# A change to a kernel

A Trainium2 kernel in raw Bass. Each change is traced through the code before it is run; then its result is given, and at the end why.

## The inputs

From the reference program:

~~~python
D_MODEL = 1024
BATCH = 1
SEQ = 256
DEPTH = 2
N_A = DEPTH // 2
N_B = DEPTH - N_A
N_EVEN = (DEPTH + 1) // 2
N_ODD = DEPTH // 2
SSM_GROUP = 16
N_GROUPS = D_MODEL // SSM_GROUP
SSM_STATE = 64
SSM_CHUNK = 128
DT_MIN = 1e-3
DT_MAX = 1e-1
N_HEADS = 8
HEAD_DIM = D_MODEL // N_HEADS
MOBA_BLOCK = 256
MOBA_TOPK = 3
QUERY_CHUNK = 16
ROPE_THETA = 500000.0
ROT_DIM = HEAD_DIM // 4
D_FF_DENSE = 2816
N_EXPERTS = 8
MOE_TOPK = 2
D_FF_EXPERT = 3584
MOE_ROWS = 256
NORM_EPS = 1e-6
NEG_INF = -1e30
kernel_name = "yoco_s5_moba_moe_hybrid"
_drawn_inputs = setup_inputs
def setup_inputs(seed: int = 0) -> dict:
    key = jax.random.key(seed)
    ks = jax.random.split(key, 24)
    f32 = jnp.float32
    D, G, P, Q = D_MODEL, N_GROUPS, SSM_STATE, SSM_GROUP
    HD = N_HEADS * HEAD_DIM
    nrm = lambda k, shape, s: jax.random.normal(k, shape, f32) * s
    x = jax.random.normal(ks[0], (BATCH, SEQ, D), f32)
    offset = jax.random.randint(ks[1], (BATCH, 1), 0, 4096, dtype=jnp.int32)
    positions = offset + jnp.arange(SEQ, dtype=jnp.int32)[None, :]
    norms = 1.0 + nrm(ks[2], (DEPTH, 4, D), 0.02)
    s5_lam_re = -0.5 + nrm(ks[3], (N_A, G, P), 0.01)
    s5_lam_im = math.pi * jnp.arange(P, dtype=f32)[None, None, :] + nrm(ks[4], (N_A, G, P), 0.01)
    s5_log_dt = jax.random.uniform(ks[5], (N_A, G), f32, math.log(DT_MIN), math.log(DT_MAX))
    s5_b_re = nrm(ks[6], (N_A, G, P, Q), (2 * Q) ** -0.5)
    s5_b_im = nrm(ks[7], (N_A, G, P, Q), (2 * Q) ** -0.5)
    s5_c_re = nrm(ks[8], (N_A, G, Q, P), 0.5)
    s5_c_im = nrm(ks[9], (N_A, G, Q, P), 0.5)
    s5_d = nrm(ks[10], (N_A, D), 0.5)
    s5_w_glu = nrm(ks[11], (N_A, D, 2 * D), D ** -0.5)
    kv_norm = 1.0 + nrm(ks[12], (D,), 0.02)
    w_kv = nrm(ks[13], (D, 2 * HD), D ** -0.5)
    w_q = nrm(ks[14], (N_B, D, HD), D ** -0.5)
    w_o = nrm(ks[15], (N_B, HD, D), HD ** -0.5)
    ffn_w1 = nrm(ks[16], (N_EVEN, D, D_FF_DENSE), D ** -0.5)
    ffn_w3 = nrm(ks[17], (N_EVEN, D, D_FF_DENSE), D ** -0.5)
    ffn_w2 = nrm(ks[18], (N_EVEN, D_FF_DENSE, D), D_FF_DENSE ** -0.5)
    moe_router = nrm(ks[19], (N_ODD, D, N_EXPERTS), D ** -0.5)
    moe_bias = nrm(ks[20], (N_ODD, N_EXPERTS), 0.01)
    moe_w1 = nrm(ks[21], (N_ODD, N_EXPERTS, D, D_FF_EXPERT), D ** -0.5)
    moe_w3 = nrm(ks[22], (N_ODD, N_EXPERTS, D, D_FF_EXPERT), D ** -0.5)
    moe_w2 = nrm(ks[23], (N_ODD, N_EXPERTS, D_FF_EXPERT, D), D_FF_EXPERT ** -0.5)
    return {"x": x, "positions": positions, "norms": norms,
            "s5_lam_re": s5_lam_re, "s5_lam_im": s5_lam_im, "s5_log_dt": s5_log_dt,
            "s5_b_re": s5_b_re, "s5_b_im": s5_b_im, "s5_c_re": s5_c_re, "s5_c_im": s5_c_im,
            "s5_d": s5_d, "s5_w_glu": s5_w_glu,
            "kv_norm": kv_norm, "w_kv": w_kv, "w_q": w_q, "w_o": w_o,
            "ffn_w1": ffn_w1, "ffn_w3": ffn_w3, "ffn_w2": ffn_w2,
            "moe_router": moe_router, "moe_bias": moe_bias,
            "moe_w1": moe_w1, "moe_w3": moe_w3, "moe_w2": moe_w2}
def setup_inputs(seed=0):
    import zlib
    import numpy as np
    out = dict(_drawn_inputs(seed))
    spreads = {}
    factors = {}
    for name, (base, spread) in spreads.items():
        noise = np.random.default_rng([zlib.crc32(name.encode()), seed]).standard_normal(out[name].shape)
        drawn = base * np.exp(spread * noise) if base else spread * noise
        out[name] = __import__('jax').numpy.asarray(drawn.astype(out[name].dtype))
    for name, factor in factors.items():
        out[name] = (out[name] * factor).astype(out[name].dtype)
    return out
~~~

## The kernel

This version passes the check below. Parts that the changes do not touch are left out, as marked.

~~~python
from contextlib import ExitStack
import numpy as np
import concourse.bass as bass
from concourse import mybir
F32 = mybir.dt.float32
F32R = mybir.dt.float32r
I32 = mybir.dt.int32
ALU = mybir.AluOpType
ACT = mybir.ActivationFunctionType
AX_X = mybir.AxisListType.X
P = 128
D = 1024
S = 256
NT = S // P
KT = D // P
G, NSTATE, CH = 64, 64, 16
STEP = 8
NC = S // STEP
GB = 8
NB = G // GB
GQ = G // 4
HEADS, DH, ROT = 8, 128, 32
HALF = ROT // 2
FD = 2816
E, FE = 8, 3584
BK = 512
# ... lines 27 to 49 left out
SPLIT = 3
# ... lines 51 to 68 left out
FFN_ORDER = swiglu_pieces(FULL + 1, True)
ORDER = swiglu_pieces(UNITS, False)
GLU0 = 0
FFN0 = GLU0 + len(GLU_ORDER)
KV0 = FFN0 + len(FFN_ORDER)
# ... lines 74 to 83 left out
        self.eng, self.sem, self.n, self.extra = eng, sem, 0, 0
# ... lines 85 to 99 left out
def trunk(nc, a, out, until="all"):
    ctx = ExitStack()
    with ctx:
        def sb(name, shape, dt=F32):
            return ctx.enter_context(nc.sbuf_tensor(name, shape, dt))
        sems = {}
        def sem(name):
            if name not in sems:
                sems[name] = ctx.enter_context(nc.semaphore(name))
            return sems[name]
        x = sb("x", [P, NT, D])
        xn = sb("xn", [P, NT, D])
# ... lines 112 to 115 left out
        tri = sb("tri", [P, P])
        ones = sb("ones", [P, P])
# ... lines 118 to 120 left out
        gcol = sb("gcol", [P, 8, KT])
        kvcol = sb("kvcol", [P, KT])
# ... lines 123 to 128 stand in the diff
        rt = sb("rt", [P, 9, NT, E])
        rs = sb("rs", [P, 8, NT])
        slot = sb("slot", [P, NT, E + 1])
        wgt = sb("wgt", [P, NT, E + 1])
        count = sb("count", [P, E + 1], I32)
        posi = sb("posi", [P, NT], I32)
        posf = sb("posf", [P, NT])
        freq = sb("freq", [P, HALF])
        rope_sin = sb("rope_sin", [P, NT * HALF])
        rope_cos = sb("rope_cos", [P, NT * HALF])
        rope_tmp = sb("rope_tmp", [P, NT * HALF])
        small = sb("small", [P, 14, G])
        with nc.sbuf_tensor("s5_ring", [P, 28672], F32) as ring, nc.sbuf_tensor("s5_work", [P, 15900], F32) as work:
# ... lines 142 to 149 left out
        mix_at = sb("mix", [P, NT * D])
        late = sb("late", [P, 7900])
        ps = ctx.enter_context(nc.psum_tensor("ps", [P, 8, BK], F32))
# ... lines 153 to 161 left out
        mix = view(mix_at, 0, NT, D)
# ... lines 163 to 184 left out
        ytile = view(work, 10304, STEP, GQ, CH)
        xT = [t[:].rearrange("p (k s) -> p k s", s=S) for t in (xT_hi, xT_lo)]
        hidT = [hidT_hi, hidT_lo]
        tmpT = view(late, 2048, KT, S)
# ... lines 189 to 204 left out
        def bcast_last(ap, n):
            return ap.rearrange("p (k o) -> p k o", o=1).broadcast_to([P, ap.shape[1], n])
        def bcast_mid(ap, n):
            return ap.rearrange("p (o k) -> p o k", o=1).broadcast_to([P, n, ap.shape[1]])
# ... lines 209 to 226 left out
        class Splitter:
            def __init__(self, make, at, end):
                self.make, self.at, self.end = make, at, end
            def upto(self, n):
                for k in range(self.at, min(n, self.end)):
                    self.make(k, 0)
                self.at = max(self.at, min(n, self.end))
# ... lines 234 to 237 left out
        ffn, attn, moe = stop >= 1, stop >= 2, stop >= 3
        END = [FFN0, KV0, MOE0, MOE0 + SPLIT][stop]
        block = ctx.enter_context(nc.Block())
        @block.sync
        def _(sp):
# ... lines 243 to 249 left out
            sp.dma_start(posi[:], a["positions"]).then_inc(sem("pos_in"), 16)
# ... lines 251 to 254 left out
            sp.dma_start(gcol[:], a["norm_cols"]).then_inc(sem("const_in"), 16)
            sp.dma_start(kvcol[:], a["kv_norm"]).then_inc(sem("const_in"), 16)
            sp.dma_start(wr[:], a["moe_router"]).then_inc(sem("const_in"), 16)
            sp.dma_start(rbias[:], a["moe_bias"].broadcast_to([P, E])).then_inc(sem("const_in"), 16)
            for t in range(NT):
                sp.wait_ge(sem("h_ready"), t + 1)
                sp.dma_start(vtok[t * NC // NT:(t + 1) * NC // NT], xn[:, t, :]).then_inc(sem("v_in"), 16)
            sp.wait_ge(sem("toep_zero"), 1)
            for half in range(2):
                sp.wait_ge(sem("taps_ready"), NB // 2 * (half + 1))
                gs = slice(half * (G // 2), (half + 1) * (G // 2))
                for m in range(STEP):
                    sp.dma_start(toep[CH * m:CH * (m + 1), gs, CH * m:P],
                                 taps[half][0:CH, :, 0:P - CH * m]).then_inc(sem("toep_in"), 16)
            def load(n, src, down=False, cols=BK):
# ... lines 270 to 272 left out
                sp.dma_start(dst[:, :, 0:cols] if cols < BK else dst, src).then_inc(landed[n % RING], 16)
# ... lines 274 to 282 left out
            sp.wait_ge(sem("toep_in"), 16 * 2 * STEP)
# ... lines 284 to 288 left out
            sp.wait_ge(sem("y_copied"), 1)
            for t in range(NT):
                for q in range(4):
                    rows = slice(q * NC + t * NC // NT, q * NC + (t + 1) * NC // NT)
                    sp.dma_start(mix[:, t, q * D // 4:(q + 1) * D // 4],
                                 ytile[rows].rearrange("c l g i -> c l (g i)")).then_inc(sem(f"y_in_{t}"), 16)
# ... lines 295 to 312 left out
            if moe:
                with sp.Fori(0, E) as i:
                    for c, (kind, j, k) in enumerate(ORDER):
                        n = MOE0 + c
                        w = a[f"moe_{kind}"][0, bass.ds(i, 1)]
                        if kind == "w2":
                            at = j * BK + k * 2 * P
                            src = w[:, at:at + 2 * P, :]
                        else:
                            src = w[:, 4 * k * P:4 * (k + 1) * P, j * BK:(j + 1) * BK]
                        sp.wait_ge(sem("low_ready"), i * PER_EXPERT + n - RING + 1)
                        sp.dma_start(piece(raw[:, n % RING, :], n, kind == "w2"),
                                     src.rearrange("o (k p) n -> p (o k) n", p=P)).then_inc(landed[n % RING], 16)
# ... lines 326 to 329 left out
        def _(pool):
            chain = Chain(pool, sem("pool_chain"))
            nc.gpsimd.memset(const[:, 0:1], EPS).then_inc(sem("eps_set"), 1)
            nc.gpsimd.memset(const[:, 1:2], HALF_PI).then_inc(sem("eps_set"), 1)
            nc.gpsimd.memset(const[:, 2:3], 0.0).then_inc(sem("eps_set"), 1)
# ... lines 335 to 340 left out
            for k in range(HALF):
                nc.gpsimd.memset(freq[:, k:k + 1], INV_FREQ[k]).then_inc(sem("iotas"), 1)
# ... lines 343 to 351 left out
            nc.gpsimd.memset(ones[:], 1.0).then_inc(sem("masks_ready"), 1)
# ... lines 353 to 358 left out
            pool.wait_ge(sem("iotas"), 3 + HALF)
# ... lines 360 to 387 left out
        def _(act):
            chain = Chain(act, sem("act_chain"))
            squared = [0]
            def squares(rows, ready=None):
                for t in range(NT):
                    if ready:
                        act.wait_ge(sem(ready), t + 1)
                    nc.scalar.activation(xn[:, t, :], rows[t], ACT.Square, accum_out=ss[:, t:t + 1])\
                        .then_inc(sem("squared"), 1)
                squared[0] += NT
            def root():
# ... lines 399 to 404 stand in the diff
                if n in TAIL_PIECES:
                    act.wait_ge(sem("ffn_tail"), 32)
                if n >= SPLIT:
                    act.wait_ge(sem("used"), i * PER_EXPERT + n - SPLIT + 1)
                nc.scalar.activation(high[:, n % SPLIT, :], raw[:, n % RING, :], ACT.Copy)\
                    .then_inc(sem("high_ready"), 1)
            pieces = Splitter(make_high, 0, END)
# ... lines 412 to 417 left out
            def high_of(src, dst, ready):
                nc.scalar.activation(dst, src, ACT.Copy).then_inc(sem(ready), 1)
# ... lines 420 to 452 left out
            def trig(src, sin, cos, tmp, unit, ready, done):
                act.wait_ge(sem(ready), 1)
                chain(nc.scalar.activation(tmp, src, ACT.Abs))
# ... lines 456 to 462 stand in the diff
                .then_inc(sem("v_grouped"), 1)
            act.wait_ge(sem("v_grouped"), 1)
            nc.scalar.activation(toep, const[:, 2:3].rearrange("p (g m) -> p g m", g=1).broadcast_to([P, G, P]),
# ... lines 466 to 480 left out
            for b in range(NB):
# ... lines 482 to 485 left out
                act.wait_ge(sem("taps_made"), b + 1)
                half, at = b // (NB // 2), (b % (NB // 2)) * GB
# ... lines 488 to 497 stand in the diff
            for n in range(NT):
                pieces.upto(4 * n + 3 + SPLIT)
                used(4 * n + 3)
                for t in range(NT):
                    if n >= 1:
# ... lines 503 to 508 stand in the diff
            if ffn:
                squares(x_rows, "added_0")
                high_of_xT("ffn")
                root()
# ... lines 513 to 518 stand in the diff
            if attn:
                squares(x_rows, "added_1")
                def heads(t, bank, dst, name):
                    nc.scalar.activation(dst, ps[:, bank, :], ACT.Copy, scale=rstd[:, t:t + 1])\
# ... lines 523 to 536 left out
                for b in range(4):
                    act.wait_ge(sem("k_transposed"), b + 1)
# ... lines 539 to 545 left out
                for b in range(4):
                    act.wait_ge(sem("q_transposed"), b + 1)
# ... lines 548 to 550 left out
                for h in range(HEADS + 3):
# ... lines 552 to 564 left out
                    if 2 <= h < HEADS + 2:
                        k = h - 2
                        act.wait_ge(sem("prob_transposed"), k + 1)
                        if k >= 2:
                            act.wait_ge(sem("o_made"), k - 1)
# ... lines 570 to 575 stand in the diff
                root()
                pieces.upto(MOE0 + SPLIT)
            if moe:
                squares(x_rows, "added_2")
# ... lines 580 to 587 left out
                def hidden(i, blocks):
# ... lines 589 to 593 left out
                    for half in range(2):
# ... lines 595 to 598 left out
                        for b in range(blocks):
                            last = nc.scalar.activation(y_rows[:, b, half * BK:(half + 1) * BK],
                                                        ps[:, 4 + 2 * b + half, :], ACT.Copy)
                        last.then_inc(sem("y_rows"), 1)
# ... lines 603 to 606 left out
                act.wait_ge(sem("routed"), 1)
                for b in range(BLOCKS):
                    by_blocks(act, 0, high_of_expert(b))
                with act.Fori(0, E) as i:
                    act.wait_ge(sem("weighted_T"), i + 1)
                    nc.scalar.activation(weightedT, ps[:, 3, :].rearrange("p (t s) -> p t s", t=BLOCKS), ACT.Copy)\
# ... lines 613 to 618 stand in the diff
        @block.vector
        def _(dve):
            chain = Chain(dve, sem("dve_chain"))
            rooted = [0]
            TT, TS, STT = nc.vector.tensor_tensor, nc.vector.tensor_scalar, nc.vector.scalar_tensor_tensor
# ... lines 624 to 627 left out
            def reduce_angle(v, tmp):
                chain(TS(tmp, v, INV_2PI, ROUND, ALU.mult, ALU.add))
                chain(TS(tmp, tmp, -ROUND, None, ALU.add))
                chain(STT(out=v, in0=tmp, scalar=-TWO_PI_HI, in1=v, op0=ALU.mult, op1=ALU.add))
                chain(STT(out=v, in0=tmp, scalar=-TWO_PI_LO, in1=v, op0=ALU.mult, op1=ALU.add))
                return TS(v, v, PI_BELOW, -PI_BELOW, ALU.min, ALU.max)
# ... lines 634 to 645 left out
            dve.wait_ge(sem("iotas"), 3 + HALF)
            chain(TT(zr, lr, dt, ALU.mult))
            chain(TT(zi, li, dt, ALU.mult))
            chain(TS(m8, zr, float(STEP), None, ALU.mult))
            TT(mag, bcast_mid(zr, NPOW), bcast_last(powers[:], G), ALU.mult).then_inc(sem("mag_in"), 1)
            chain(reduce_angle(zi, tmp))
            chain(TS(zi, zi, INV_2PI, None, ALU.mult))
            chain(TT(ang, bcast_mid(zi, NPOW), bcast_last(powers[:], G), ALU.mult))
# ... lines 654 to 664 stand in the diff
            chain(TT(sinn, sinn, mag, ALU.mult))
            re, im = slice(0, 64), slice(64, P)
            up, down = slice(0, STEP + 1), slice(STEP + 1, NPOW)
# ... lines 668 to 700 left out
            for b in range(2 * NB):
# ... lines 702 to 716 left out
                TT(dst, dst, prod[b % 2][:, 0:GB * n * CH].rearrange("p (g n i) -> p g n i", n=n, i=CH),
                   ALU.add).then_inc(sem("summed"), 1)
# ... lines 719 to 727 left out
            chain(TT(bsum, bsum, state, ALU.add))
            flat = "p g c -> p (g c)"
            nc.vector.tensor_tensor_scan(state.rearrange(flat), decay.rearrange(flat), bsum.rearrange(flat),
# ... lines 731 to 736 stand in the diff
            dve.wait_ge(sem("gain_b_in"), 16)
# ... lines 738 to 752 stand in the diff
                    .then_inc(sem("low_ready"), 1)
            pieces = Splitter(make_low, 0, END)
            def used(n, i=0):
                dve.wait_ge(sem("used"), i * PER_EXPERT + n + 1)
            def swiglu(base, i, walk, order, at0, units, blocks, scaled=False):
                one, at = BLOCKS // blocks, {q: at0 + c for c, q in enumerate(order)}
                end = at0 + len(order)
                for j in range(units + 1):
# ... lines 761 to 767 left out
                    if j < units:
# ... lines 769 to 772 left out
                        for b in range(blocks):
# ... lines 774 to 777 left out
                            if scaled:
                                ins = STT(out=hid[b][:, 0:w], in0=up3, scalar=rstd[:, b:b + 1],
                                          in1=gate_sb[b][:, 0:w], op0=ALU.mult, op1=ALU.mult)
# ... lines 781 to 786 stand in the diff
                TT(xT[1][:, 2 * b:2 * b + 2, :], ps[:, b, :].rearrange("p (k s) -> p k s", k=2),
                   xT[0][:, 2 * b:2 * b + 2, :].bitcast(F32), ALU.subtract).then_inc(sem("gT_ready"), 1)
            for n in range(NT):
                pieces.upto(4 * n + 3 + SPLIT)
# ... lines 791 to 794 left out
            mix_rows = [mix[:, t, :] for t in range(NT)]
            def post(rows, gain, gain_sem, name):
                inverse_root()
                dve.wait_ge(sem(gain_sem), 16)
                for t in range(NT):
# ... lines 800 to 810 stand in the diff
                        TT(xT[1][:, 2 * b - 2:2 * b, :], tmpT[:, 2 * b - 2:2 * b, :],
                           xT[0][:, 2 * b - 2:2 * b, :].bitcast(F32), ALU.subtract).then_inc(sem(name + "_xT"), 1)
            def root_of_x():
                rooted[0] += 1
                dve.wait_ge(sem("root"), rooted[0])
                nc.vector.reciprocal(rstd[:], sd[:]).then_inc(sem("rstd_ready"), 1)
            post(mix_rows, gain_a, "gain_1_in", "added_0" if ffn else "x_final")
            if ffn:
                dve.wait_ge(sem("const_in"), 64)
                by_channel("ffn", gcol[:, 2, :])
                pieces.upto(FFN0 + SPLIT)
# ... lines 822 to 827 stand in the diff
                pieces.upto(KV0 + SPLIT)
                root_of_x()
                dve.wait_ge(sem("rope_done"), 2)
                turned = [0]
                def turn_heads(t, rows, done):
                    src = rows.rearrange("p (h d) -> p h d", d=DH)
# ... lines 834 to 841 left out
                    TT(x2, rot[2], rot[3], ALU.add).then_inc(sem(done), 1)
# ... lines 843 to 879 left out
                            .then_inc(sem("oT_ready"), 1)
                pieces.upto(MOE0 + SPLIT - 1)
# ... lines 882 to 888 stand in the diff
                wide = lambda ap: bcast_last(ap, E)
                chain(nc.vector.tensor_copy(iota_e, bcast_mid(iota_c[:, 0:E], NT)))
# ... lines 891 to 897 stand in the diff
                    chain(TT(eq, lg, wide(m), ALU.is_equal))
                    chain(STT(out=cand, in0=eq, scalar=-99.0, in1=far, op0=ALU.mult, op1=ALU.add))
                    chain(nc.vector.tensor_reduce(i, cand, axis=AX_X, op=ALU.min))
                    chain(TT(oh, iota_e, wide(i), ALU.is_equal))
                    if oh is oh1:
                        chain(STT(out=lg, in0=oh, scalar=NEG, in1=lg, op0=ALU.mult, op1=ALU.add))
                TT(gap, m2, m1, ALU.subtract).then_inc(sem("gap_ready"), 1)
                TT(sel, oh1, oh2, ALU.add).then_inc(sem("sel_ready"), 1)
                for t in range(NT):
                    TS(xn[:, t, :], x[:, t, :], rstd[:, t:t + 1], None, ALU.mult).then_inc(sem("moe_xn"), 1)
                dve.wait_ge(sem("gap_exp"), 1)
                chain(TS(den, gap, 1.0, None, ALU.add))
# ... lines 910 to 912 left out
                chain(TT(w, oh2, wide(w2), ALU.mult))
                chain(TT(w, w, cand, ALU.add))
# ... lines 915 to 926 stand in the diff
                dve.wait_ge(sem("routed"), 1)
                def one_hots(i):
# ... lines 929 to 935 left out
                def gathered_in(b):
                    def steps(i, blocks):
                        if b < blocks:
                            dve.wait_ge(sem("gathered"), after(i * BLOCKS, 0, b, blocks))
                            TT(tmpTe[:, b], ps[:, 2 * b:2 * b + 2, :].rearrange("p b (k s) -> p (b k) s", s=P),
                               bcast_last(gcol[:, 6, :], P), ALU.mult).then_inc(sem("expert_v"), BLOCKS // blocks)
# ... lines 942 to 955 left out
                with dve.Fori(0, E) as i:
# ... lines 957 to 962 left out
                    for k, q in enumerate((0, 2, 1, 3)):
                        dve.wait_ge(sem("combined"), i * 4 + k + 1)
                        dst = acc[:, q // 2, (q % 2) * BK:(q % 2 + 1) * BK]
                        TT(dst, dst, ps[:, 4 + q, :], ALU.add).then_inc(sem("added"), 1)
# ... lines 967 to 970 left out
        def _(pe):
            mm = nc.tensor.matmul
# ... lines 973 to 982 left out
            def up_half(banks, lhs, n, k, i=0):
# ... lines 984 to 987 left out
                for b, bank in enumerate(banks):
                    for f in range(4):
                        last = mm3(ps[:, bank, :], lhs(b, 4 * k + f), [t[:, f, :] for t in w],
                                   k == 0 and f == 0, k == 1 and f == 3)
                last.then_inc(sem("used"), 1)
            def swiglu(base, i, order, at0, units, blocks, lhs, y_free, around_last_T=None,
                       up_banks_free=lambda: None):
                one, at = BLOCKS // blocks, {q: at0 + c for c, q in enumerate(order)}
                for j in range(units + 1):
# ... lines 997 to 1000 left out
                    if j >= 1:
# ... lines 1002 to 1005 left out
                        for b in range(blocks):
                            pe.wait_ge(sem("hid_ready"), after(base, j - 1, b, blocks))
                            for f in range(m):
                                last = nc.tensor.transpose(ps[:, 2 + b, f * P:(f + 1) * P],
                                                           hid[b][:, f * P:(f + 1) * P], ident[:])
                            last.then_inc(sem("hid_T"), one)
# ... lines 1012 to 1015 left out
                    if j >= 1:
# ... lines 1017 to 1019 left out
                        for k in range(m // 2):
# ... lines 1021 to 1024 left out
                            for half in range(2):
                                for b in range(blocks):
                                    for f in range(2):
                                        last = mm3(ps[:, 4 + 2 * b + half, :],
# ... lines 1029 to 1031 left out
                                if ends and half == 0 and around_last_T:
                                    last.then_inc(sem("first_halves"), 1)
                            last.then_inc(sem("used"), 1)
                    if j < units and width(order, j, units) == BK:
                        if j == 0:
                            up_banks_free()
                        for k in range(2):
# ... lines 1039 to 1052 stand in the diff
                last = nc.tensor.transpose(ps[:, g // 16, (g % 16) * NC:(g % 16 + 1) * NC],
                                           vgrp[:, g].rearrange("p l i -> p (l i)"), ident[0:NC, 0:NC])
            last.then_inc(sem("u_transposed"), 1)
            def chunk_sums(b):
                pe.wait_ge(sem("wint_ready"), b + 1)
                for k in range(GB):
                    g = b * GB + k
                    q, at = g % 4, (g // 4) % 4 * P
                    last = mm(ps[32 * q:32 * q + 32, 4 + g // 16, at:at + P], useq[:, g, :],
                              wint[b % 2][:, k, :], start=True, stop=True, tile_position=(0, 32 * q))
                last.then_inc(sem("chunk_sums"), 1)
            pe.wait_ge(sem("useq_ready"), 1)
            for b in range(NB):
# ... lines 1066 to 1068 left out
                for k in range(GB):
                    last = nc.tensor.transpose(ps[:, 2 * (b % 2) + k // 4, (k % 4) * P:(k % 4 + 1) * P],
                                               ba[b % 2][:, k, :], ident[:])
                last.then_inc(sem("ba_transposed"), 1)
# ... lines 1073 to 1075 left out
            def swap_parts(src):
                flat = src.rearrange("p g c -> p (g c)")
                for b in range(4):
                    last = mm(ps[:, 4 + b, :], swap[:], flat[:, b * BK:(b + 1) * BK], start=True, stop=True)
                last.then_inc(sem("swapped"), 1)
            pe.wait_ge(sem("swap_ready"), 1)
            for b in range(NB):
                if b == 2:
                    pe.wait_ge(sem("sums_copied"), 1)
                    for k in range(G // 4):
                        last = nc.tensor.transpose(ps[:, 4 + k // 4, (k % 4) * P:(k % 4 + 1) * P],
                                                   sums[:, k, :], ident[:])
                    last.then_inc(sem("sums_T"), 1)
# ... lines 1089 to 1094 left out
                for k in range(GB):
                    g = b * GB + k
                    last = mm(ps[0:CH, 2 * (b % 2) + k // 4, (k % 4) * P:(k % 4 + 1) * P], bstk[:, g, :],
                              ca[:, g, 0:STEP, :].rearrange("p n i -> p (n i)"), start=True, stop=True)
                last.then_inc(sem("taps_made"), 1)
# ... lines 1100 to 1102 left out
            pe.wait_ge(sem("toep_in"), 16 * 2 * STEP)
            for own in (True, False):
                if not own:
                    pe.wait_ge(sem("states_ready"), 1)
                for g4 in range(GQ):
                    for q in range(4):
                        g = q * GQ + g4
                        dst = ps[32 * q:32 * q + 32, (0 if own else 4) + g4 // 4, (g4 % 4) * P:(g4 % 4 + 1) * P]
                        if own:
                            left, right = useq[:, g, :], toep[:, g, :]
                        else:
                            left = sprev[:, g, 0:NC]
                            right = ca[:, g, 1:STEP + 1, :].rearrange("p n i -> p (n i)")
# ... lines 1116 to 1144 stand in the diff
                    up_half([2 * c + t for t in range(NT)], by_token, n, k)
# ... lines 1146 to 1152 stand in the diff
                    if h < HEADS:
                        if h >= 3:
                            pe.wait_ge(sem("exped"), NT * (h - 2))
                        s = ps[:, SCORES[h % 3], :]
                        mm(s[:, 0:P], qT[:, h, 0:P], kT[:, h, 0:P], start=True, stop=False)
                        mm(s[:, 0:P], ident[:], mask[:], start=False, stop=True)
# ... lines 1159 to 1162 left out
                    if 2 <= h < HEADS + 2:
# ... lines 1164 to 1167 left out
                        for m in range(3):
                            last = nc.tensor.transpose(ps[:, 2 + k % 2, m * P:(m + 1) * P],
                                                       prob[k % 3][:, m * P:(m + 1) * P], ident[:])
                        last.then_inc(sem("prob_transposed"), 1)
                    if h >= 3:
# ... lines 1173 to 1177 left out
                        mm(ps[:, 4 + k % 2, 0:P], v[:, 0, cols], probT[k % 2][:, 0, :], start=True, stop=True)
                        mm(ps[:, 4 + k % 2, P:S], v[:, 0, cols], probT[k % 2][:, 1, :], start=True, stop=False)
                        mm(ps[:, 4 + k % 2, P:S], v[:, 1, cols], probT[k % 2][:, 2, :], start=False, stop=True)\
                            .then_inc(sem("o_made"), 1)
                pe.wait_ge(sem("oT_ready"), HEADS)
                for n in range(O0, MOE0):
# ... lines 1184 to 1205 stand in the diff
                        kt = 4 * half + k
                        for t in range(NT):
                            last = mm(ps[:, 2 * b + half, k * P:(k + 1) * P],
                                      xn[:, t, kt * P:(kt + 1) * P], onehot[:, t, b * P:(b + 1) * P],
# ... lines 1210 to 1229 left out
                def combine(i, blocks):
                    for q in (0, 2, 1, 3):
                        t, half = q // 2, q % 2
                        pe.wait_ge(sem("y_rows"), 2 * i + half + 1)
                        for b in range(blocks):
                            last = mm(ps[:, 4 + q, :], weightedT[:, b, t * P:(t + 1) * P],
                                      y_rows[:, b, half * BK:(half + 1) * BK], start=(b == 0), stop=(b == blocks - 1))
                        last.then_inc(sem("combined"), 1)
                pe.wait_ge(sem("routed"), 1)
# ... lines 1239 to 1242 left out
                with pe.Fori(0, E) as i:
                    pe.wait_ge(sem("xTe_ready"), (i + 1) * BLOCKS)
                    pe.wait_ge(sem("weighted_ready"), NT * i + NT)
                    for b in range(BLOCKS):
                        for t in range(NT):
                            last = nc.tensor.transpose(ps[:, 3, b * S + t * P:b * S + (t + 1) * P],
                                                       weighted[:, t, b * P:(b + 1) * P], ident[:])
                    last.then_inc(sem("weighted_T"), 1)
# ... lines 1251 to 1269 left out
~~~

## The check

Each version is built for the chip and then run in the instruction-level simulator with its race detector on. The run must end, and the outputs must be finite and agree with the reference within bounds. A version can fail by a data race, a semaphore race, a deadlock, NaN or inf, wrong values, a read of memory that it has not written, or a refusal by the build. The simulator fills memory that was never written with NaN and refuses most reads of bytes that still belong to an earlier tile. The race detector takes semaphore waits and drains, with what follows from them, as order. Queue order serves between TensorE's matmuls and transposes, except in the row-tile case below; on another engine it does not order a compute instruction's write after an earlier compute instruction's read, whatever the distance. It also counts as data races, when nothing orders them, two engines on one PSUM bank and 32-partition quadrant, reads included; two matmuls from different row tiles of one tiling mode into one bank and quadrant; and two Pool instructions in which different Q7 cores both read or both write the same 16 partitions, the cores being counted from each operand's start partition. A wait on an engine's compute instruction covers its earlier compute instructions. Most reads of SBUF or PSUM bytes last written under another tensor's name are refused, padding included.

## Change 1, to the kernel above

~~~diff
--- before.py
+++ after.py
@@ -123,6 +123,7 @@
         ss = sb("ss", [P, NT])
         sd = sb("sd", [P, NT])
         rstd = sb("rstd", [P, NT])
+        scratch = sb("scratch", [P, 1])
         const = sb("const", [P, 3])
         wr = sb("wr", [P, KT, E])
         rbias = sb("rbias", [P, E])
@@ -399,6 +400,8 @@
                 act.wait_ge(sem("squared"), squared[0])
                 nc.scalar.activation(sd[:], ss[:], ACT.Sqrt, bias=const[:, 0:1], scale=1.0 / D)\
                     .then_inc(sem("root"), 1)
+            def load_root_table():
+                nc.scalar.activation(scratch[:], const[:, 0:1], ACT.Sqrt)
             x_rows, mix_rows = ([buf[:, t, :] for t in range(NT)] for buf in (x, mix))
             def make_high(n, i):
                 act.wait_ge(landed[n % RING], 16 * (n // RING + 1) + i * (16 * PER_EXPERT // RING))
@@ -456,7 +459,6 @@
                 nc.scalar.activation(sin, src, ACT.Sin, scale=unit).then_inc(sem(done), 1)
                 nc.scalar.activation(cos, tmp, ACT.Sin, bias=const[:, 1:2], scale=-unit).then_inc(sem(done), 1)
             trig(ang, sinn, cosn, tmpn, CYCLE, "ang_ready", "trig_ready")
-            trig(rope_sin[:], rope_sin[:], rope_cos[:], rope_tmp[:], 1.0, "rope_ready", "rope_done")
             act.wait_ge(sem("v_in"), 16 * NT)
             nc.scalar.activation(vgrp.rearrange("p g l i -> p l g i"),
                                  vtok.rearrange("p l (g i) -> p l g i", i=CH), ACT.Copy)\
@@ -488,10 +490,12 @@
                 nc.scalar.activation(taps[half][0:CH, at:at + GB, :], ps[0:CH, 2 * (b % 2):2 * (b % 2) + 2, :]
                                      .rearrange("p b (g m) -> p (b g) m", m=P), ACT.Copy)\
                     .then_inc(sem("taps_ready"), 1)
-            act.wait_ge(sem("gelu_in"), NT)
+            trig(rope_sin[:], rope_sin[:], rope_cos[:], rope_tmp[:], 1.0, "rope_ready", "rope_done")
+            act.wait_ge(sem("y_made"), 2)
+            pieces.upto(GLU0 + SPLIT)
             for t in range(NT):
+                act.wait_ge(sem("gelu_in"), t + 1)
                 nc.scalar.activation(xn[:, t, :], mix[:, t, :], ACT.Gelu_apprx_tanh).then_inc(sem("g_ready"), 1)
-            pieces.upto(GLU0 + SPLIT)
             for b in range(4):
                 act.wait_ge(sem("g_transposed"), b + 1)
                 high_of(ps[:, b, :].rearrange("p (k s) -> p k s", k=2), xT[0][:, 2 * b:2 * b + 2, :], "g_high")
@@ -503,6 +507,7 @@
                         act.wait_ge(sem("glu_out"), NT * (n - 1) + t + 1)
                     nc.scalar.activation(gate_sb[t], ps[:, 4 * n + 2 + t, :], ACT.Sigmoid)\
                         .then_inc(sem("glu_sig"), 1)
+            load_root_table()
             act.wait_ge(sem("glu_out"), NT * NT)
             squares(mix_rows)
             root()
@@ -513,6 +518,8 @@
                 pieces.upto(FFN0 + SPLIT)
                 act.wait_ge(sem("rstd_ready"), 1)
                 swiglu(0, 0, pieces, FFN_ORDER, FFN0, FULL + 1, NT, scaled=True)
+                load_root_table()
+                pieces.upto(KV0 + SPLIT - 1)
                 used(KV0 - 1)
                 squares([product_rows(4 + 2 * t) for t in range(NT)])
                 root()
@@ -570,6 +577,7 @@
                         nc.scalar.activation(probT[k % 2], ps[:, 2 + k % 2, 0:384]
                                              .rearrange("p (m s) -> p m s", m=3), ACT.Copy)\
                             .then_inc(sem("probT_ready"), 1)
+                load_root_table()
                 pieces.upto(MOE0 + SPLIT - 1)
                 used(MOE0 - 1)
                 squares([product_rows(2 * t) for t in range(NT)])
@@ -613,6 +621,7 @@
                         .then_inc(sem("weightedT_ready"), 1)
                     by_blocks(act, i, hidden)
                     by_blocks(act, i + 1, high_of_expert(1))
+                load_root_table()
                 act.wait_ge(sem("acc_done"), 1)
                 squares(mix_rows)
                 root()
@@ -654,11 +663,6 @@
             less_integer(ang, tmpn).then_inc(sem("ang_ready"), 1)
             chain(TS(r8, zi, float(STEP), None, ALU.mult))
             less_integer(r8, tmp).then_inc(sem("r8_ready"), 1)
-            dve.wait_ge(sem("pos_in"), 16)
-            chain(nc.vector.tensor_copy(posf[:], posi[:]))
-            chain(TT(rope_sin[:].rearrange("p (t k) -> p t k", t=NT), bcast_last(posf[:], HALF),
-                     bcast_mid(freq[:], NT), ALU.mult))
-            reduce_angle(rope_sin[:], rope_tmp[:]).then_inc(sem("rope_ready"), 1)
             dve.wait_ge(sem("mag_ready"), 2)
             dve.wait_ge(sem("trig_ready"), 2)
             chain(TT(cosn, cosn, mag, ALU.mult))
@@ -731,6 +735,11 @@
                                          0.0, ALU.mult, ALU.add).then_inc(sem("scanned"), 1)
             dve.wait_ge(sem("scanned"), 1)
             chain(TT(bsum, state, cos_c, ALU.mult))
+            dve.wait_ge(sem("pos_in"), 16)
+            chain(nc.vector.tensor_copy(posf[:], posi[:]))
+            chain(TT(rope_sin[:].rearrange("p (t k) -> p t k", t=NT), bcast_last(posf[:], HALF),
+                     bcast_mid(freq[:], NT), ALU.mult))
+            reduce_angle(rope_sin[:], rope_tmp[:]).then_inc(sem("rope_ready"), 1)
             dve.wait_ge(sem("swapped"), 2)
             chain(TT(decay, swapped, sin_c, ALU.mult))
             TT(sprev[:, :, 1:NC + 1], bsum, decay, ALU.subtract).then_inc(sem("states_ready"), 1)
@@ -738,15 +747,6 @@
             dve.wait_ge(sem("v_in"), 16 * NT)
             for t in range(NT):
                 chain(TT(xn[:, t, :], xn[:, t, :], gain_b[:], ALU.mult))
-            dve.wait_ge(sem("y_made"), 1)
-            own, before = (ps[:, k:k + 4, :].rearrange("p b (g l i) -> p (b g) l i", l=STEP, i=CH) for k in (0, 4))
-            y_all = ytile.rearrange("p l g i -> p g l i")
-            chain(nc.vector.tensor_copy(y_all, own))
-            dve.wait_ge(sem("y_made"), 2)
-            TT(y_all, y_all, before, ALU.add).then_inc(sem("y_copied"), 1)
-            for t in range(NT):
-                dve.wait_ge(sem(f"y_in_{t}"), 64)
-                TT(mix[:, t, :], mix[:, t, :], xn[:, t, :], ALU.add).then_inc(sem("gelu_in"), 1)
             def make_low(n, i):
                 dve.wait_ge(sem("high_ready"), i * PER_EXPERT + n + 1)
                 TT(low[:, n % SPLIT, :], raw[:, n % RING, :], high[:, n % SPLIT, :].bitcast(F32), ALU.subtract)\
@@ -781,6 +781,16 @@
                             else:
                                 ins = TT(hid[b][:, 0:w], gate_sb[b][:, 0:w], up3, ALU.mult)
                             ins.then_inc(sem("hid_ready"), one)
+            dve.wait_ge(sem("y_made"), 1)
+            own, before = (ps[:, k:k + 4, :].rearrange("p b (g l i) -> p (b g) l i", l=STEP, i=CH) for k in (0, 4))
+            y_all = ytile.rearrange("p l g i -> p g l i")
+            chain(nc.vector.tensor_copy(y_all, own))
+            dve.wait_ge(sem("y_made"), 2)
+            TT(y_all, y_all, before, ALU.add).then_inc(sem("y_copied"), 1)
+            pieces.upto(GLU0 + SPLIT - 1)
+            for t in range(NT):
+                dve.wait_ge(sem(f"y_in_{t}"), 64)
+                TT(mix[:, t, :], mix[:, t, :], xn[:, t, :], ALU.add).then_inc(sem("gelu_in"), 1)
             pieces.upto(GLU0 + SPLIT)
             for b in range(4):
                 dve.wait_ge(sem("g_high"), b + 1)
@@ -800,11 +810,11 @@
                     chain(STT(out=xn[:, t, :], in0=rows[t], scalar=rstd[:, t:t + 1], in1=gain[:],
                               op0=ALU.mult, op1=ALU.mult))
                     TT(x[:, t, :], x[:, t, :], xn[:, t, :], ALU.add).then_inc(sem(name), 1)
-            def by_channel(name, gains):
+            def by_channel(name, gains, bank=0):
                 for b in range(4 + 1):
                     if b < 4:
                         dve.wait_ge(sem("q_in_transposed" if name == "q" else name + "_transposed"), b + 1)
-                        TT(tmpT[:, 2 * b:2 * b + 2, :], ps[:, b, :].rearrange("p (k s) -> p k s", k=2),
+                        TT(tmpT[:, 2 * b:2 * b + 2, :], ps[:, bank + b, :].rearrange("p (k s) -> p k s", k=2),
                            bcast_last(gains[:, 2 * b:2 * b + 2], S), ALU.mult).then_inc(sem(name + "_v"), 1)
                     if b >= 1 and name != "moe":
                         dve.wait_ge(sem(name + "_high"), b)
@@ -822,6 +832,7 @@
                 root_of_x()
                 dve.wait_ge(sem("rstd_ready"), 1)
                 swiglu(0, 0, pieces, FFN_ORDER, FFN0, FULL + 1, NT, scaled=True)
+                pieces.upto(KV0 + SPLIT - 1)
                 post([product_rows(4 + 2 * t) for t in range(NT)], gain_b, "gain_2_in", "added_1" if attn else "x_final")
             if attn:
                 by_channel("kv", kvcol[:])
@@ -882,7 +893,7 @@
                 post([product_rows(2 * t) for t in range(NT)], gain_a, "gain_3_in", "added_2" if moe else "x_final")
                 pieces.upto(MOE0 + SPLIT)
             if moe:
-                by_channel("moe", gcol[:, 6, :])
+                by_channel("moe", gcol[:, 6, :], 4)
                 inverse_root()
                 lg, eq, cand, oh1, oh2, sel, w, iota_e, far = (rt[:, k] for k in range(9))
                 m1, i1, m2, i2, gap, den, w1, w2 = (rs[:, k, :] for k in range(8))
@@ -891,7 +902,7 @@
                 chain(TS(far, iota_e, 99.0, None, ALU.add))
                 dve.wait_ge(sem("logits"), 1)
                 for t in range(NT):
-                    chain(STT(out=lg[:, t, :], in0=ps[:, 4, t * E:(t + 1) * E], scalar=rstd[:, t:t + 1],
+                    chain(STT(out=lg[:, t, :], in0=ps[:, 0, t * E:(t + 1) * E], scalar=rstd[:, t:t + 1],
                               in1=rbias[:], op0=ALU.mult, op1=ALU.add))
                 for m, i, oh in ((m1, i1, oh1), (m2, i2, oh2)):
                     chain(nc.vector.reduce_max(m, lg, AX_X))
@@ -915,12 +926,12 @@
                 chain(nc.vector.tensor_copy(wgt[:, :, 0:E], w))
                 chain(nc.vector.memset(wgt[:, :, E:E + 1], 0.0))
                 dve.wait_ge(sem("places"), 1)
-                place = ps[:, 5, 0:NT * E].rearrange("p (t e) -> p t e", t=NT)
+                place = ps[:, 1, 0:NT * E].rearrange("p (t e) -> p t e", t=NT)
                 chain(STT(out=cand, in0=place, scalar=1.0, in1=sel, op0=ALU.add, op1=ALU.mult))
                 chain(TS(slot[:, :, 0:E], cand, -1.0, None, ALU.add))
                 chain(nc.vector.memset(slot[:, :, E:E + 1], -1.0))
                 chain(nc.vector.memset(count[:, E:E + 1], 0))
-                nc.vector.tensor_copy(count[:, 0:E], ps[:, 6, 0:E]).then_inc(sem("routed"), 1)
+                nc.vector.tensor_copy(count[:, 0:E], ps[:, 2, 0:E]).then_inc(sem("routed"), 1)
                 for t in range(NT):
                     nc.vector.memset(acc[:, t, :], 0.0).then_inc(sem("added"), 2)
                 dve.wait_ge(sem("added"), 4)
@@ -1039,14 +1050,17 @@
                             up_half([2 + b for b in range(blocks)], lhs, at[("w3", j, k)], k, i)
             def by_token(b, kt):
                 return [t[:, kt, b * P:(b + 1) * P] for t in xT]
-            def transposes(src, name, bank=0):
-                for b in range(4):
-                    for k in range(2):
-                        for t in range(NT):
+            def transposes(src, ready, name, bank=0):
+                for t in range(NT):
+                    if ready:
+                        pe.wait_ge(sem(ready), t + 1)
+                    for b in range(4):
+                        for k in range(2):
                             kt = 2 * b + k
                             last = nc.tensor.transpose(ps[:, bank + b, k * S + t * P:k * S + (t + 1) * P],
                                                        src[:, t, kt * P:(kt + 1) * P], ident[:])
-                    last.then_inc(sem(name), 1)
+                        if t == NT - 1:
+                            last.then_inc(sem(name), 1)
             pe.wait_ge(sem("ident_ready"), 1)
             pe.wait_ge(sem("v_grouped"), 1)
             for g in range(G):
@@ -1116,29 +1130,26 @@
                         last = mm(dst, left, right, start=True, stop=True, tile_position=(0, 32 * q))
                 last.then_inc(sem("y_made"), 1)
             pe.wait_ge(sem("y_copied"), 1)
-            pe.wait_ge(sem("g_ready"), NT)
-            transposes(xn, "g_transposed")
+            transposes(xn, "g_ready", "g_transposed")
             channels_ready("gT_ready")
             for n in range(NT):
                 for c in range(4):
                     up_half([4 * n + 2 * (c // 2) + t for t in range(NT)], by_token, GLU0 + 4 * n + c, c % 2)
             if ffn:
-                pe.wait_ge(sem("added_0"), NT)
-                transposes(x, "ffn_transposed")
+                transposes(x, "added_0", "ffn_transposed")
                 channels_ready("ffn_xT")
                 swiglu(0, 0, FFN_ORDER, FFN0, FULL + 1, NT, by_token, lambda: None)
             if attn:
-                pe.wait_ge(sem("added_1"), NT)
-                transposes(x, "kv_transposed")
+                transposes(x, "added_1", "kv_transposed")
                 channels_ready("kv_xT")
                 for n in range(KV0, Q0):
                     c, k = divmod(n - KV0, 2)
                     up_half([2 * c + t for t in range(NT)], by_token, n, k)
                 pe.wait_ge(sem("k_copied"), 2 * NT)
-                transposes(x, "q_in_transposed")
+                transposes(x, None, "q_in_transposed")
                 pe.wait_ge(sem("k_turned"), 2 * NT)
                 pe.wait_ge(sem("v_copied"), 2 * NT)
-                transposes(mix, "k_transposed", 4)
+                transposes(mix, None, "k_transposed", 4)
                 channels_ready("q_xT")
                 for n in range(Q0, O0):
                     c, k = divmod(n - Q0, 2)
@@ -1146,7 +1157,7 @@
                 pe.wait_ge(sem("q_copied"), 2 * NT)
                 pe.wait_ge(sem("q_turned"), 2 * NT)
                 pe.wait_ge(sem("kT_ready"), 4)
-                transposes(mix, "q_transposed", 4)
+                transposes(mix, None, "q_transposed", 4)
                 pe.wait_ge(sem("qT_ready"), 4)
                 pe.wait_ge(sem("masks_ready"), 3)
                 for h in range(HEADS + 3):
@@ -1184,22 +1195,21 @@
                     c, k = divmod(n - O0, 2)
                     up_half([2 * t + c for t in range(NT)], by_token, n, k)
             if moe:
-                pe.wait_ge(sem("added_2"), NT)
-                transposes(x, "moe_transposed")
+                transposes(x, "added_2", "moe_transposed", 4)
                 pe.wait_ge(sem("moe_v"), 4)
                 for t in range(NT):
                     for kt in range(KT):
-                        last = mm(ps[:, 4, t * E:(t + 1) * E], tmpT[:, kt, t * P:(t + 1) * P], wr[:, kt, :],
+                        last = mm(ps[:, 0, t * E:(t + 1) * E], tmpT[:, kt, t * P:(t + 1) * P], wr[:, kt, :],
                                   start=(kt == 0), stop=(kt == KT - 1))
                 last.then_inc(sem("logits"), 1)
                 pe.wait_ge(sem("sel_ready"), 1)
                 pe.wait_ge(sem("masks_ready"), 3)
                 sel = rt[:, 5]
-                mm(ps[:, 5, 0:E], tri[:], sel[:, 0, :], start=True, stop=True)
-                mm(ps[:, 5, E:2 * E], ones[:], sel[:, 0, :], start=True, stop=False)
-                mm(ps[:, 5, E:2 * E], tri[:], sel[:, 1, :], start=False, stop=True)
-                mm(ps[:, 6, 0:E], ones[:], sel[:, 0, :], start=True, stop=False)
-                mm(ps[:, 6, 0:E], ones[:], sel[:, 1, :], start=False, stop=True).then_inc(sem("places"), 1)
+                mm(ps[:, 1, 0:E], tri[:], sel[:, 0, :], start=True, stop=True)
+                mm(ps[:, 1, E:2 * E], ones[:], sel[:, 0, :], start=True, stop=False)
+                mm(ps[:, 1, E:2 * E], tri[:], sel[:, 1, :], start=False, stop=True)
+                mm(ps[:, 2, 0:E], ones[:], sel[:, 0, :], start=True, stop=False)
+                mm(ps[:, 2, 0:E], ones[:], sel[:, 1, :], start=False, stop=True).then_inc(sem("places"), 1)
                 def gather_half(i, b, half):
                     pe.wait_ge(sem("onehot_ready"), NT * i + NT)
                     for k in range(4):
~~~

### Trace

1. Hunks in order.
- `scratch` [P,1] is added; `load_root_table()` on ACT writes it by a Sqrt of `const[:, 0:1]`.
- The rope `trig` moves on ACT from before the `v_in` wait to after the taps loop.
- ACT waits `y_made` 2, makes high pieces 0..2, then runs Gelu per t on `gelu_in` t+1.
- `load_root_table()` is called at four places; the FFN one is followed by `pieces.upto(KV0 + SPLIT - 1)`.
- DVE: the rope angle moves after the scan; the `y_made` block moves below the `pieces` definition, with `upto(GLU0 + SPLIT - 1)` before the `y_in` waits.
- `by_channel` gains `bank`; MoE uses banks 4..7.
- DVE gets `upto(KV0 + SPLIT - 1)` before the FFN `post`.
- Logits, places and counts move from banks 4, 5, 6 to 0, 1, 2.
- PE `transposes` becomes t-outer with a wait per t.

2. `scratch`: four writes on ACT, no reader. Could they race as writes to the same bytes? After the first call come `squares` and `root()`, and root waits `act.wait_ge(sem("squared"), squared[0])`, an ACT semaphore that covers the earlier Sqrt. The same stands after each later call. `const[:, 0:1]` is written once by Pool; the first root needs the same column as bias, and any `eps_set` wait for it is in left-out lines, before GLU. A [P,1] tensor costs a few bytes; the total cannot be formed.

3. Rope on DVE. The `iotas` wait, 3 + HALF, stands earlier on DVE, so `freq` is written. `pos_in` is waited beside the copy. Each step is chained, and the last TS increments `rope_ready`. ACT's `trig` waits 1, chains Abs into `rope_tmp`, then does both Sins.
Can ACT block DVE by waiting here? `rope_ready` needs the scan, which needs sums copied and transposed; PE does `sums_T` at b == 2 after `sums_copied`. The printed ACT code after trig waits only `y_made`, `gelu_in` and later things, none of which the scan needs. The rope code precedes DVE's `swapped` wait and touches no PSUM. DVE waits `rope_done` 2 only in attention. No cycle.

4. ACT early pieces. `make_high(0..2)` waits `landed`, and n < SPLIT needs no `used`. Does `high` overwrite live S5 bytes? Everything PE reads is finished at `y_made` 2, and DVE's S5 work before `states_ready` precedes that through PE's wait. Still live: `ytile`, at words 10304..12351 of `work`, then read by the `y_in` DMAs. The placement of `raw`, `high`, `low` is in left-out lines. For size: one expert has 7 units of 6 pieces, 42, and `16 * PER_EXPERT // RING` wants RING to divide it; with RING 7, raw + high + low is 13 × 2048 = 26624 words, which would fit in the 28672 of `s5_ring`, away from `work`. This is consistent, though not printed.

5. Deadlock among ACT, DVE, SP at GLU. DVE: `y_made` 2, `y_copied`, lows 0 and 1 (needing `high_ready` 2), then `y_in_0`. ACT: `y_made` 2, highs 0..2, then `gelu_in` 1. SP: `y_in` needs `y_copied`, which needs PE and DVE. Loads 0..2 lie before or after that, and neither place waits on ACT's gelu in any printed line. Low 2 comes after the mix adds and needs `high_ready` 3, already made. This closes.

6. Gelu per t. DVE adds mix[t] from xn[t], increments `gelu_in` to t+1; ACT then writes xn[t]. At t = 0 DVE may be on xn[:, 1], which is disjoint. PE waits `y_copied`, so both engines' reads of banks 0..7 are over, then `g_ready` 1 and 2 in turn.

7. `transposes`. t = 0 fills columns 0:128 and 256:384 of banks 0..3; t = 1 fills the rest and increments once per bank, b = 0..3. Could a consumer read bank b while PE writes it? Bank b's last write is the one carrying the increment; later writes go to higher banks. The count still reaches 4. Calls with `None` keep their waits just above.

8. Early t = 0 writes. `added_0` ≥ 1: post reads mix, not PSUM; all GLU reads precede it through `glu_out`. Banks 0..3 are free. `added_1` ≥ 1: DVE may still read `product_rows(6)`, within banks 4..7, while PE writes 0..3; the earlier up and transpose banks 0..3 were read before `hid_ready` and the hidT copies that PE consumed. `added_2` ≥ 1: DVE may still read `product_rows(2)`, banks 2 and 3; PE now writes 4..7. The attention readers of 4..7 ended before `oT_ready` HEADS. x[:, 0] is final when read; DVE is then writing only x[:, 1].

9. MoE banks. Logits are written to bank 0 after `moe_v` 4; those increments follow both `post` rows on DVE, so the reads of banks 0..3 are over, and ACT's squares are over through root. DVE reads bank 0 after `logits`; PE then waits `sel_ready`, later than that read, before banks 1 and 2. Widths agree: E at t*E in bank 0, 2E in bank 1, E in bank 2. `start=True` clears the bits of the bank on each first matmul; in bank 1 the [0:E] group is complete by then, and by the Trainium skill's PSUM page only bits, not data, are cleared.
Gather then overwrites bank 2b + half, that is 0..3. Do reads of banks 1 and 2 end first? The copy of bank 2 increments `routed`, and PE has `pe.wait_ge(sem("routed"), 1)`; the chained read of bank 1 is earlier on DVE. Banks 4..7 were read by `by_channel` before `moe_v` 4. Any further left-out reader of the old banks cannot be seen.

10. FFN prefetch. Piece KV0+1 needs `used` ≥ KV0-1, that is all but the last FFN piece, already bound to happen; DVE's lows follow `high_ready`. Slot n % 3 of `low` is freed by the same `used`, through ACT's wait. Neither `root` nor `post` is needed by PE for those counts. One exposure: SP must load KV0 and KV0+1 without first waiting for `added_1`, for example to reload `gain_b`. Those SP lines are left out; printed lines show no such wait.

11. Weighing. No fault follows from printed lines. The riskiest new accesses are PE's t = 0 transposes under `added_2` ≥ 1, closed by `transposes(x, "added_2", "moe_transposed", 4)`, and the reuse of banks 0..2, closed by `moe_v` 4 and `routed`. What remains is the unseen overlay and the SP order at KV0. The forecast is a pass.

Verdict before the run: it passes the check (chance of passing: 82 in 100).

### Result

The version passed the check.

## Why change 1 passed

A near version failed with a data race:

~~~text
PsumBankConflict: PSUM bank conflict (core 0): PE WRITE(ps) and the earlier DVE READ(ps) both use PSUM bank 2, partitions 0-31, and nothing orders them: the earlier instruction is DVE instruction #342 and engine PE is only synchronized with DVE instructions through #341.
[cut]
~~~

From that version to this one (the hunks that bear on the fault; 3 others are left out):

~~~diff
--- before.py
+++ after.py
@@ -811,9 +811,9 @@
                               op0=ALU.mult, op1=ALU.mult))
                     TT(x[:, t, :], x[:, t, :], xn[:, t, :], ALU.add).then_inc(sem(name), 1)
-            def by_channel(name, gains):
+            def by_channel(name, gains, bank=0):
                 for b in range(4 + 1):
                     if b < 4:
                         dve.wait_ge(sem("q_in_transposed" if name == "q" else name + "_transposed"), b + 1)
-                        TT(tmpT[:, 2 * b:2 * b + 2, :], ps[:, b, :].rearrange("p (k s) -> p k s", k=2),
+                        TT(tmpT[:, 2 * b:2 * b + 2, :], ps[:, bank + b, :].rearrange("p (k s) -> p k s", k=2),
                            bcast_last(gains[:, 2 * b:2 * b + 2], S), ALU.mult).then_inc(sem(name + "_v"), 1)
                     if b >= 1 and name != "moe":
@@ -894,5 +894,5 @@
                 pieces.upto(MOE0 + SPLIT)
             if moe:
-                by_channel("moe", gcol[:, 6, :])
+                by_channel("moe", gcol[:, 6, :], 4)
                 inverse_root()
                 lg, eq, cand, oh1, oh2, sel, w, iota_e, far = (rt[:, k] for k in range(9))
@@ -1196,9 +1196,9 @@
                     up_half([2 * t + c for t in range(NT)], by_token, n, k)
             if moe:
-                transposes(x, "added_2", "moe_transposed")
+                transposes(x, "added_2", "moe_transposed", 4)
                 pe.wait_ge(sem("moe_v"), 4)
                 for t in range(NT):
                     for kt in range(KT):
-                        last = mm(ps[:, 4, t * E:(t + 1) * E], tmpT[:, kt, t * P:(t + 1) * P], wr[:, kt, :],
+                        last = mm(ps[:, 0, t * E:(t + 1) * E], tmpT[:, kt, t * P:(t + 1) * P], wr[:, kt, :],
                                   start=(kt == 0), stop=(kt == KT - 1))
                 last.then_inc(sem("logits"), 1)
~~~

The tightest place is the MoE call of `transposes`. It now starts after `added_2` reaches 1, while DVE still has row t = 1 of the attention `post` to read. The output projection writes banks `2 * t + c`, so row 1 lies in banks 2 and 3. The definition of `product_rows` is not printed, but `product_rows(2 * t)` fits that.

This version keeps PE away with `transposes(x, "added_2", "moe_transposed", 4)`, which writes banks 4 to 7, and `by_channel("moe", gcol[:, 6, :], 4)` reads them there. The logits go to bank 0, and only after `pe.wait_ge(sem("moe_v"), 4)`, whose increments follow both `post` rows on DVE.

The near version had the same per-row wait but put the transposes at bank 0. Its t = 0 pass writes banks 0 to 3. The message names a PE write against DVE's read of bank 2, with PE synchronized through #341 only. Likely #341 is the add that raises `added_2` to 1, and #342 the `scalar_tensor_tensor` that reads row 1.

The rule stands in the check and on the skill's PSUM page: two engines on one bank and 32-partition quadrant need an order, whatever the columns. Before the change, `pe.wait_ge(sem("added_2"), NT)` gave it. The near version on a chip: not run.

The trace in hindsight. Step 8 decided it: with `added_2` at 1, DVE "may still read `product_rows(2)`, banks 2 and 3; PE now writes 4..7". That is the near version's conflict, found without its message. Step 9 closes the reuse of bank 0 by `moe_v` 4.

Step 8 has one false remark: "DVE is then writing only x[:, 1]". `post` first writes `xn[:, t, :]` too, so `xn[:, 1, :]` is also written; PE reads `x` there, so nothing follows.

Step 4 rested on a guessed RING of 7 and an unseen layout, step 10 on unseen SP lines, step 2 on an unseen `eps_set` wait, and step 8 on the unseen `product_rows`. The pass settles, for the simulator, the overlay and SP-order doubts.

To carry over. When a wait for all rows becomes a wait per row, list the PSUM banks the producer of the later rows still reads, and check that the early row's writes touch none of them, whatever the columns.
